# A change to a kernel

A Trainium2 kernel in raw Bass. Each change is traced through the code before it is run; then its result is given, and at the end why.

## The inputs

From the reference program:

~~~python
D_MODEL = 1024
BATCH = 1
SEQ = 512
DEPTH = 1
HEAD_DIM = 64
A_HEADS = 8
DIL_PATTERNS = ((128, 1), (512, 4), (2048, 16))
DIL_BLOCK = 128
B_HEADS = 8
B_KV_HEADS = 2
B_GROUP = B_HEADS // B_KV_HEADS
CMP_LEN = 32
CMP_STRIDE = 16
CMP_HIDDEN = 128
SEL_BLOCK = 64
SEL_TOPN = 16
SEL_Q_CHUNK = 64
CMP_OVERLAP = (1.0, 2.0, 2.0, 2.0, 1.0)
WIN_LEN = 512
WIN_BLOCK = 128
N_BRANCH = 3
REL_BUCKETS = 32
REL_MAX_DIST = 2048
N_HEADS_TOTAL = A_HEADS + B_HEADS
FFN_HIDDEN = ((-(-8 * D_MODEL // 3)) + 255) // 256 * 256
RMS_EPS = 1e-6
A_WIDTH = A_HEADS * HEAD_DIM
B_WIDTH = B_HEADS * HEAD_DIM
KV_WIDTH = B_KV_HEADS * HEAD_DIM
GATE_WIDTH = B_HEADS * N_BRANCH
IN_SPLITS = (A_WIDTH, A_WIDTH, A_WIDTH, B_WIDTH, KV_WIDTH, KV_WIDTH, KV_WIDTH, KV_WIDTH, KV_WIDTH, KV_WIDTH, GATE_WIDTH)
IN_WIDTH = sum(IN_SPLITS)
SCALE = HEAD_DIM ** -0.5
DEPTH_2 = 2
GRID_W = 64
CTX_LEN = 256
AXIS_DIM = HEAD_DIM // 2
ROPE_THETA = 10000.0
EPS = 1e-6
Q_BLOCK = 128
N_MOD = 6
GLA_HEADS = 4
def setup_inputs(seed=0):
    out = dict(first_inputs(seed))
    for name, value in second_inputs(seed + 1).items():
        if name != "x":
            out[name + "_2"] = value
    return out
def setup_inputs(seed=0):
    import zlib
    import numpy as np
    out = dict(_drawn_inputs(seed))
    spreads = {}
    factors = {'norm1_g': 4.904,
     'rel_bias': 3.523,
     'cmp_k_b1': 8.0,
     'cmp_v_b1': 5.941,
     'norm2_g': 3.127,
     'norm_mix_2': 5.705,
     'norm_ffn_2': 3.452,
     'gla_gate_b_2': 4.685,
     'gla_out_norm_2': 8.0,
     'att_q_norm_2': 8.0,
     'att_k_norm_2': 8.0,
     'swa_sink_2': 8.0,
     'swa_q_norm_2': 8.0,
     'swa_k_norm_2': 8.0,
     'router_group_b_2': 7.654,
     'router_expert_b_2': 7.583}
    for name, (base, spread) in spreads.items():
        noise = np.random.default_rng([zlib.crc32(name.encode()), seed]).standard_normal(out[name].shape)
        drawn = base * np.exp(spread * noise) if base else spread * noise
        out[name] = jnp.asarray(drawn.astype(out[name].dtype))
    for name, factor in factors.items():
        out[name] = (out[name] * factor).astype(out[name].dtype)
    return out
~~~

## The kernel

This version passes the check below. Parts that the changes do not touch are left out, as marked.

~~~python
from contextlib import ExitStack
import numpy as np
import concourse.bass as bass
from concourse import mybir
F32 = mybir.dt.float32
U8, U32, I32 = mybir.dt.uint8, mybir.dt.uint32, mybir.dt.int32
ALU = mybir.AluOpType
ACT = mybir.ActivationFunctionType
AXX = mybir.AxisListType.X
P = 128
D = 1024
DK = D // P
SEQ, CTX = 512, 256
ST, CT = SEQ // P, CTX // P
NT = ST + CT
# ... lines 16 to 19 left out
IN_W = 3 * 512 + 512 + 6 * 128 + 24
AQ, AK, AV, BQ = 0, 512, 1024, 1536
KC, VC, KSL, VSL, KW, VW, GL = (2048 + 128 * i for i in range(7))
CMP_LEN, CMP_STRIDE, CMP_HID = 32, 16, 128
NCMP = SEQ // CMP_STRIDE - 1
FFN = 2816
BUCKETS, MAX_DIST = 32, 2048
ROW = 640
# ... lines 28 to 33 left out
NEXP, NGRP, EXH = 16, 4, 256
# ... lines 35 to 38 left out
def _t5_bucket(dist):
    half = BUCKETS // 2
# ... lines 41 to 83 left out
class Tally:
    def __init__(self, sem):
        self.sem, self.total = sem, 0
    def reserve(self, n):
        base = self.total
        self.total += n
        return base
class Chain:
    def __init__(self, eng, sem):
        self.eng, self.sem, self.n = eng, sem, 0
# ... lines 94 to 99 left out
class Banks:
    def __init__(self, k, owners, first=0, count=8, lane=0):
        self.k, self.owners, self.first, self.count = k, owners, first, count
        self.full_sem, self.taken_sems = k.lanes[lane]
        self.full = self.full_sem.reserve(len(owners))
        self.base = {e: self.taken_sems[e].reserve(sum(o == e for o in owners)) for e in ("act", "dve")}
    def bank(self, u):
        return self.k.ps[:, self.first + u % self.count, :]
    def may_fill(self, pe, u):
        if u >= self.count:
            self.taken(pe, u - self.count)
    def taken(self, eng, v):
        o = self.owners[v]
        eng.wait_ge(self.taken_sems[o].sem, self.base[o] + self.owners[:v + 1].count(o))
    def filled(self, ins):
        ins.then_inc(self.full_sem.sem, 1)
    def await_full(self, eng, u):
        eng.wait_ge(self.full_sem.sem, self.full + u + 1)
    def take(self, u, ins):
        ins.then_inc(self.taken_sems[self.owners[u]].sem, 1)
# ... lines 120 to 122 left out
    def __init__(self, k):
        self.k = k
    def tensor(self, pe):
        pass
    def vector(self, dve, ch):
        pass
    def scalar(self, act, ch):
        pass
# ... lines 131 to 133 left out
    def __init__(self, k, *parts):
        super().__init__(k)
        self.parts = parts
    def tensor(self, pe):
        for s in self.parts:
            s.tensor(pe)
    def vector(self, dve, ch):
        for s in self.parts:
            s.vector(dve, ch)
    def scalar(self, act, ch):
        for s in self.parts:
            s.scalar(act, ch)
# ... lines 146 to 148 left out
def alternate(n):
    return ["act" if i % 2 else "dve" for i in range(n)]
class Ring:
    def __init__(self, k):
        self.k, self.loads, self.next = k, [], 0
        self.landed_at, self.count = [], [0] * SLOTS
# ... lines 155 to 160 left out
    def slot(self, n):
        return self.k.ring[:, n % SLOTS, :]
    def await_landed(self, pe, n):
        pe.wait_ge(self.k.landed[n % SLOTS], self.landed_at[n])
# ... lines 165 to 181 left out
def plan_columns(k, w, k0, kn, c0, cn):
    src = w[k0 * P:(k0 + kn) * P, c0:c0 + cn].rearrange("(c p) n -> p c n", p=P)
    return k.rg.plan([(lambda s: s[:, 0:kn * cn].rearrange("p (c n) -> p c n", c=kn), src)])
class Linear(Stage):
    def __init__(self, k, lhs, nk, w, width, tiles, take, owners=None, rows=P):
        super().__init__(k)
        self.lhs, self.tiles, self.take_fn, self.nk, self.rows = lhs, tiles, take, nk, rows
        self.blocks = []
        for c0 in range(0, width, 512):
            cn = min(512, width - c0)
            slots = [(k0, min(4, nk - k0), plan_columns(k, w, k0, min(4, nk - k0), c0, cn)) for k0 in range(0, nk, 4)]
            self.blocks.append((c0, cn, slots))
        n = len(self.blocks) * len(tiles)
        self.banks = Banks(k, owners or alternate(n))
    def tensor(self, pe):
        k, u0 = self.k, 0
        for c0, cn, slots in self.blocks:
# ... lines 199 to 215 left out
    def _take(self, eng, name, ch):
        u = 0
        for c0, cn, _ in self.blocks:
            for t in self.tiles:
                if self.banks.owners[u] == name:
                    self.banks.await_full(eng, u)
                    self.banks.take(u, self.take_fn(eng, name, ch, t, c0, cn, self.banks.bank(u)[:, 0:cn]))
                u += 1
    def vector(self, dve, ch):
        self._take(dve, "dve", ch)
    def scalar(self, act, ch):
        self._take(act, "act", ch)
def copy(eng, name, out, src, scale=None):
    if name == "act":
        return eng.activation(out, src, ACT.Copy, scale=1.0 if scale is None else scale)
    if scale is None:
        return eng.tensor_copy(out, src)
    return eng.tensor_scalar(out, src, scale, None, ALU.mult)
class Norm(Stage):
    def __init__(self, k, sets, banks=8):
        super().__init__(k)
        self.sets = sets
        self.tiles = [t for ts, _, _ in sets for t in ts]
        self.units = [(i, c) for i in range(len(sets)) for c in range(DK)]
        self.banks = Banks(k, alternate(len(self.units)), 0, banks)
        self.sq = k.norm_squares.reserve(len(self.tiles))
        self.rt = k.norm_roots.reserve(1)
        self.hn = k.norm_rows.reserve(len(self.tiles))
    def scalar(self, act, ch):
        k = self.k
        for i, t in enumerate(self.tiles):
            act.activation(k.HN[:, t, :], k.X[:, t, :], ACT.Square,
                           accum_out=k.ss[:, t:t + 1]).then_inc(k.norm_squares.sem, 1)
        act.wait_ge(k.norm_mean.sem, self.mean + 1)
        t0, t1 = self.tiles[0], self.tiles[-1] + 1
        act.activation(k.ss2[:, t0:t1], k.ss2[:, t0:t1], ACT.Sqrt).then_inc(k.norm_roots.sem, 1)
        self._take(act, "act")
# ... lines 253 to 273 left out
    def _take(self, eng, name):
# ... lines 275 to 289 left out
def norm_stage(k, sets, banks=8):
# ... lines 291 to 293 left out
class Transposes(Stage):
    def __init__(self, k, units):
        super().__init__(k)
        self.units = units
        self.banks = Banks(k, alternate(len(units)))
    def tensor(self, pe):
        for u, (src, rows, tiles, dst, scale) in enumerate(self.units):
            self.banks.may_fill(pe, u)
            for j, t in enumerate(tiles):
                last = pe.transpose(self.banks.bank(u)[0:rows, j * P:(j + 1) * P], src(t), self.k.ident[:, :])
            self.banks.filled(last)
    def _take(self, eng, name):
        for u, (src, rows, tiles, dst, scale) in enumerate(self.units):
            if self.banks.owners[u] == name:
                self.banks.await_full(eng, u)
                self.banks.take(u, copy(eng, name, dst, self.banks.bank(u)[0:rows, 0:len(tiles) * P], scale))
    def vector(self, dve, ch):
        self._take(dve, "dve")
    def scalar(self, act, ch):
        self._take(act, "act")
class PairAttention(Stage):
    def __init__(self, k, packs, width, off_p, off_t, sbufs, tbanks, loads=None, side=None):
# ... lines 316 to 319 left out
        self.units = [(pi, ui, u) for pi, pk in enumerate(packs) for ui, u in enumerate(pk["units"])]
# ... lines 321 to 323 left out
        owners, self.chunks, self.rb = [], [[] for _ in self.units], {}
# ... lines 325 to 348 left out
        self.add = k.packs_added.reserve(sum(not pk["first"] for pk in packs))
# ... lines 350 to 383 left out
    def tensor(self, pe):
        k, N = self.k, len(self.units)
        for i in range(N + 3):
            if i < N:
# ... lines 388 to 395 left out
                else:
                    n, at = u["n"], 0
                    half = n // 2 if n > 512 else 512
                    for kT, kn in u["keys"]:
                        done = 0
# ... lines 401 to 447 left out
                    for a in range(self.packs[pi]["tiles"]):
# ... lines 449 to 472 left out
                    m = 2 * self.packs[pi]["tiles"]
# ... lines 474 to 483 left out
                act.activation(self.raw(pi), self.split(pi, self.O(self.packs[pi]["tiles"] * P)),
                               ACT.Copy).then_inc(k.out_taken.sem, 1)
        if self.side:
            self.side.scalar_end(act)
    def _copies(self, eng, name, j):
        if not 0 <= j < len(self.units):
            return
        rows = NCMP if self.units[j][2]["cmp"] else P
        for c, h, b0, bn in self.chunks[j]:
            if self.t.owners[c] == name:
                self.t.await_full(eng, c)
# ... lines 495 to 498 left out
    def vector(self, dve, ch):
# ... lines 500 to 503 left out
        for i in range(N + 4):
            if i < N:
# ... lines 506 to 511 left out
                if i >= 2:
                    dve.wait_ge(k.psum_full.sem, self.t.full + self.chunks[i - 2][-1][0] + 1)
# ... lines 514 to 525 left out
                else:
                    for h in range(2):
                        c = 2 * ui + h
                        bias = u["bias"](h) if u["bias"] is not None else k.zeros[:, 0:n]
                        sink = self.packs[pi]["sink"]
# ... lines 531 to 535 left out
                    m = self.packs[pi]["tiles"]
# ... lines 537 to 541 left out
                if u.get("frees"):
                    dve.wait_ge(k.scores_topped.sem, self.s_top + 2 * i + 2)
                    dve.drain().then_inc(k.bias_used.sem, 1)
# ... lines 545 to 547 left out
            if pi is not None:
                pk = self.packs[pi]
                r = self.rb[pi]
                self.t.await_full(dve, r)
                dve.wait_ge(k.out_taken.sem, self.o_out + pi + 1)
                raw = self.raw(pi)
                self.t.take(r, dve.tensor_tensor(raw, self.split(pi, self.t.bank(r)[:, 0:pk["tiles"] * P]), raw, ALU.mult))
                self.t.taken(dve, r)
                dve.drain().then_inc(k.packs_scaled.sem, 1)
            pi = self.ended(i - 1)
            if pi is not None:
                pk = self.packs[pi]
                m = 2 * pk["tiles"]
# ... lines 561 to 571 left out
                if pk["gate"] is not None:
# ... lines 573 to 575 left out
                    ins = dve.tensor_tensor(rd3, rd3, pk["gate"], ALU.mult)
                ins.then_inc(k.recips_done.sem, 1)
            self._copies(dve, "dve", i - 1)
    def gpsimd(self, pool, ch):
# ... lines 580 to 583 left out
        for q, heads in enumerate(self.loads):
# ... lines 585 to 588 left out
            for h, src in enumerate(heads):
                pool.dma_start(k.bias[:, q % 2, h, :], src).then_inc(k.bias_landed[q % 2].sem, 16)
# ... lines 591 to 599 left out
class Load(Stage):
    def __init__(self, k, pairs):
        super().__init__(k)
        self.pairs = pairs
        self.base = k.small_landed.reserve(16 * len(pairs))
    def gpsimd(self, pool, ch):
        for dst, src in self.pairs:
            pool.dma_start(dst, src).then_inc(self.k.small_landed.sem, 16)
        pool.wait_ge(self.k.small_landed.sem, self.base + 16 * len(self.pairs))
class ModStart(Stage):
    def __init__(self, k):
        super().__init__(k)
        self.clear = k.step_done.reserve(1)
    def vector(self, dve, ch):
        k = self.k
        dve.memset(k.sc[:, :, :], 0.0).then_inc(k.step_done.sem, 1)
        ch.step(dve.memset(k.modb, 0.0))
    def scalar(self, act, ch):
# ... lines 618 to 628 stand in the diff
        self.k, self.dram, self.bank, self.hooks = k, dram, bank, hooks
        n = len(self.ROUNDS)
        self.slots = []
        for i, (l, r) in enumerate(self.ROUNDS):
            for c in range(DK):
                src = A["mod_w_2"][l][c * P:(c + 1) * P, 2048 * r:2048 * (r + 1)]
# ... lines 635 to 642 left out
        self.turned, self.taken = k.mods_turned.reserve(n), k.mods_taken.reserve(n)
# ... lines 644 to 652 left out
    def tensor(self, pe, hook):
# ... lines 654 to 658 left out
        for i, c in self.steps(hook):
            if c < DK:
                n = self.slots[DK * i + c]
                if c == 0 and i:
                    pe.wait_ge(k.mods_taken.sem, self.taken + i)
                k.rg.await_landed(pe, n)
# ... lines 665 to 669 left out
                else:
                    last.then_inc(k.mods_full.sem, 1)
                    pe.drain().then_inc(k.weights_used, 1)
# ... lines 673 to 677 left out
    def vector(self, dve, ch, hook):
# ... lines 679 to 681 left out
        for i, c in self.steps(hook):
# ... lines 683 to 690 left out
            elif c == DK:
                dve.wait_ge(k.mods_turned.sem, self.turned + i + 1)
# ... lines 693 to 695 left out
                if r == 2:
                    dve.wait_ge(k.mods_taken.sem, self.taken + i + 1)
# ... lines 698 to 714 left out
class BiasRows(Stage):
    def __init__(self, k, table, hot, buf):
        super().__init__(k)
        self.table, self.hot, self.buf = table, hot, buf
        self.banks = Banks(k, ["dve"] * 4, 6, 2, lane=1)
        self.units = [(s, c0, min(512, ROW - c0)) for s in range(2) for c0 in (0, 512)]
    def tensor(self, pe):
        for u, (s, c0, cn) in enumerate(self.units):
            self.banks.may_fill(pe, u)
            self.banks.filled(pe.matmul(self.banks.bank(u)[0:8, 0:cn], self.table[:, 8 * s:8 * s + 8],
                                        self.hot[:, s, c0:c0 + cn], start=True, stop=True))
    def vector(self, dve, ch):
        for u, (s, c0, cn) in enumerate(self.units):
            self.banks.await_full(dve, u)
            self.banks.take(u, dve.tensor_copy(self.buf[:, s, c0:c0 + cn], self.banks.bank(u)[0:8, 0:cn]))
class BiasSpread(Stage):
    def __init__(self, k, buf, dram, spread):
        super().__init__(k)
        self.buf, self.dram, self.spread = buf, dram, spread
        self.stored = k.small_landed.reserve(16)
    def gpsimd(self, pool, ch):
        pool.dma_start(self.dram.rearrange("(a h) n -> h a n", a=2), self.buf).then_inc(self.k.small_landed.sem, 16)
        pool.wait_ge(self.k.small_landed.sem, self.stored + 16)
        rows = bass.AP(tensor=self.dram.tensor, offset=self.dram.offset, ap=[[ROW, 16], [0, P], [1, ROW]])
        pool.dma_start(self.spread, rows).then_inc(self.k.bias_spread, 16)
class Compress(Stage):
# ... lines 741 to 743 left out
        self.slots = []
# ... lines 745 to 754 left out
        self.hid = k.cmphid
    def tensor(self, pe):
        k = self.k
        for i in range(2):
            pe.wait_ge(k.step_done.sem, self.blk_ready + i + 1)
            for half in range(2):
                n = self.slots[2 * i + half]
                k.rg.await_landed(pe, n)
                w = k.rg.slot(n).rearrange("p (l h) -> p l h", l=16)
# ... lines 764 to 770 stand in the diff
        pe.wait_ge(k.gates_done.sem, self.hid_done + 2)
        for g in range(2):
            last = pe.matmul(k.ps[64 * g:64 * g + 64, 4, 0:NCMP], k.w2[:, 0, :], self.hid[:, 0, g * NCMP:(g + 1) * NCMP],
                             start=True, stop=True)
        last.then_inc(k.psum_full.sem, 1)
        for g in range(2):
# ... lines 777 to 783 stand in the diff
            pos = k.posT[:, :].unsqueeze(1)
# ... lines 785 to 790 stand in the diff
        dve.tensor_copy(k.vcmp[0:NCMP, :], k.ps[0:NCMP, 5, 0:2 * HD])
    def scalar(self, act, ch):
        k = self.k
# ... lines 794 to 815 stand in the diff
        self.zw, self.parts, self.tmp, self.rope = zw, parts, tmp, rope
        self.asked = k.norm_mean.reserve(len(parts))
        self.got = k.norm_roots.reserve(len(parts))
    def scalar(self, act, ch):
        k = self.k
        for i in range(len(self.parts)):
            act.wait_ge(k.norm_mean.sem, self.asked + i + 1)
            self.scalar_part(act, i)
# ... lines 824 to 827 left out
    def vector(self, dve, ch):
        k = self.k
        for i in range(len(self.parts)):
            self.vector_part(dve, ch, i)
# ... lines 832 to 834 left out
        for tiles, c0, heads, groups in self.parts[i:i + 1]:
# ... lines 836 to 873 left out
class OddIn(Stage):
    def __init__(self, k, lhs, w, gains, tmp, rope):
        super().__init__(k)
        self.lhs = lhs
        allt, seq = list(range(NT)), list(range(ST))
        self.blocks = [(c0, cn, ts, [plan_columns(k, w, k0, 4, c0, cn) for k0 in (0, 4)])
                       for c0, cn, ts in ((OK_, 256, allt), (OQ, 512, seq), (OQ + 512, 512, seq))]
        self.units = [(b, t) for b, x in enumerate(self.blocks) for t in x[2]]
        self.banks = Banks(k, ["act"] * len(self.units))
# ... lines 883 to 885 left out
    def tensor(self, pe):
        k = self.k
        for u, (b, t) in enumerate(self.units):
            c0, cn, ts, slots = self.blocks[b]
            if t == ts[0]:
                for s in slots:
                    k.rg.await_landed(pe, s)
# ... lines 893 to 897 left out
            if t == ts[-1]:
                pe.drain().then_inc(k.weights_used, 2)
    def scalar(self, act, ch):
        k = self.k
        z = k.Zb(OD_W)
        for u, (b, t) in enumerate(self.units):
            c0, cn = self.blocks[b][0:2]
            self.banks.await_full(act, u)
# ... lines 906 to 913 left out
    def vector(self, dve, ch):
        for i in range(len(self.heads.parts)):
            self.banks.taken(dve, NT - 1 + i)
            self.heads.vector_part(dve, ch, i)
class RowNorm(Stage):
    def __init__(self, k, tiles, gain):
        super().__init__(k)
        self.tiles, self.gain = tiles, gain
        self.sq = k.norm_squares.reserve(len(tiles))
        self.mean = k.norm_mean.reserve(1)
        self.rt = k.norm_roots.reserve(1)
    def scalar(self, act, ch):
        k = self.k
        for t in self.tiles:
            act.activation(k.HN[:, t, :], k.X[:, t, :], ACT.Square,
                           accum_out=k.ss[:, t:t + 1]).then_inc(k.norm_squares.sem, 1)
        act.wait_ge(k.norm_mean.sem, self.mean + 1)
        n = len(self.tiles)
        act.activation(k.ss2[:, 0:n], k.ss2[:, 0:n], ACT.Sqrt).then_inc(k.norm_roots.sem, 1)
# ... lines 933 to 942 left out
class EvenIn(Stage):
# ... lines 944 to 947 left out
        self.heads, self.pairs = heads, pairs
# ... lines 949 to 952 left out
        self.blocks = [(c0, cn, [plan_columns(k, w, k0, 4, c0, cn) for k0 in (0, 4)])
                       for c0, cn in ((EQ, 512), (EK, 256), (GV, 512), (GR, 512))]
# ... lines 955 to 964 left out
        self.at = {x: n for n, x in enumerate(keys)}
# ... lines 966 to 971 left out
    def half(self, x, h, side):
# ... lines 973 to 975 left out
    def tensor(self, pe):
# ... lines 977 to 983 left out
        pe.drain().then_inc(k.weights_used, 2)
# ... lines 985 to 1030 left out
    def units(self, pe, n):
        k = self.k
        for x in range(self.unit, self.unit + n):
            b, t = x // NT, x % NT
            c0, cn, slots = self.blocks[b]
# ... lines 1036 to 1098 left out
        before = [self.ORDER[d].index(t) for d in range(2)]
# ... lines 1100 to 1120 left out
        for i, (src, dst, ts, scale) in enumerate(self.pairs):
# ... lines 1122 to 1126 left out
    def head_copies(self, act, which):
        for i in which:
            src, dst, ts, scale = self.pairs[i]
# ... lines 1130 to 1142 left out
        ch.step(act.activation(k.gE, k.gE, ACT.Exp, scale=-1.0))
        ch.wait()
        act.activation(k.gE, k.gE, ACT.Ln, bias=1.0).then_inc(k.gla_logs.sem, 1)
# ... lines 1146 to 1156 left out
        act.activation(k.gKD, k.gKD, ACT.Exp, scale=1.0 / 16.0).then_inc(k.gla_exp.sem, 1)
        act.activation(k.gQD, k.gb, ACT.Exp, scale=1.0 / 16.0).then_inc(k.gla_exp.sem, 1)
# ... lines 1159 to 1188 left out
        act.activation(x, x, ACT.Exp, scale=1.0 / 16.0).then_inc(k.gla_exp.sem, 1)
    def copies(self, act, n):
        z = self.k.Zb(EV_W)
        for x in range(self.copied, self.copied + n):
            b, t = x // NT, x % NT
            c0, cn, _ = self.blocks[b]
# ... lines 1195 to 1263 left out
    def score_copies(self, dve, lv):
        k = self.k
        for v in range(NT):
# ... lines 1267 to 1270 left out
            if lv < 0:
                eye = k.ident[:, :].unsqueeze(1).to_broadcast((P, 4, P))
                ins = dve.scalar_tensor_tensor(acc, ps, 2.0, eye, ALU.mult, ALU.mult)
# ... lines 1274 to 1292 left out
    def state_sums(self, dve, ch, i):
        k = self.k
        for d in range(2):
# ... lines 1296 to 1301 left out
            for p in range(2):
                ins = dve.scalar_tensor_tensor(k.gS[:, d, i, p, :], k.gS[:, d, i - 1, p, :], k.gdecay[:, d, p * NT + t:p * NT + t + 1],
# ... lines 1304 to 1341 left out
    def __init__(self, k, pairs):
        super().__init__(k)
        self.pairs = pairs
        self.base = k.gate_rows.reserve(16 * len(pairs))
    def gpsimd(self, pool, ch):
        for dst, src in self.pairs:
            pool.dma_start(dst, src).then_inc(self.k.gate_rows.sem, 16)
    def vector(self, dve, ch):
        dve.wait_ge(self.k.gate_rows.sem, self.base + 16 * len(self.pairs))
# ... lines 1351 to 1353 left out
        self.l, self.tiles, self.rows_out = l, tiles, rows
        self.banks = Banks(k, ["dve"] * len(tiles), 0, 6)
        self.rows = Banks(k, ["act"] * (2 * len(tiles)), 6, 2, lane=1)
# ... lines 1357 to 1365 left out
        for dst, src in loads:
# ... lines 1367 to 1459 left out
    def __init__(self, k, n):
        super().__init__(k)
        self.n, self.m = n, pairs_bound(n * P)
        self.banks = Banks(k, ["dve"] * 3)
        self.hot = k.step_done.reserve(2)
        self.ready = k.lists_ready.reserve(1)
# ... lines 1466 to 1488 left out
        either, rank, before, tmp = (x[:, 0:n, :] for x in (mo.either, mo.rank, mo.prior, mo.tmp))
        at, at_pair, at_row = (x[:, 0:2 * n] for x in (mo.at, mo.at_pair, mo.at_row))
# ... lines 1491 to 1540 left out
    def __init__(self, k, l, A, router, dispatch, gu_full, y_full):
        self.k, self.w, self.gu_full, self.y_full = k, A["experts"][l], gu_full, y_full
        self.n0 = k.rg.lend(self)
        self.freed, self.lists = router.freed, dispatch.ready
        uses = [len(range(a, NEXP, PLACES)) for a in range(PLACES)]
        self.gu_landed = [t.reserve(32 * n) for t, n in zip(k.gu_landed, uses)]
        self.down_landed = [t.reserve(16 * n) for t, n in zip(k.down_landed, uses)]
        self.ready = k.experts_ready.reserve(2 * NEXP)
# ... lines 1549 to 1580 left out
    def columns(self, e, j, c0, n=512):
        return self.k.places[:, bass.ds(e % PLACES, 1), j, c0:c0 + n].rearrange("p o n -> p (o n)")
class Experts(Stage):
    def __init__(self, k, l, A, router, dispatch, rows, y):
        super().__init__(k)
        self.m, self.rows, self.y, self.router = dispatch.m, rows, y, router
# ... lines 1587 to 1608 left out
    def tensor(self, pe):
        k, w, m = self.k, self.w, self.m
        ps, mo = k.ps, k.mo
# ... lines 1612 to 1635 left out
        before = None
# ... lines 1637 to 1661 left out
        pe.drain().then_inc(k.weights_used, SLOTS)
# ... lines 1663 to 1665 left out
    def scalar(self, act, ch):
        k, mo, ps = self.k, self.k.mo, self.k.ps
# ... lines 1668 to 1692 left out
        def step(b, p, final):
# ... lines 1694 to 1700 left out
            act.activation(mo.silu[:, p, :], ps[:, p, 0:EXH], ACT.Silu).then_inc(self.silu_ready[0], 1)
# ... lines 1702 to 1707 left out
            act.activation(mo.hidT[:, p].rearrange("p c n -> p (c n)"), ps[:, 4 + 3 * p, 0:EXH], ACT.Copy).then_inc(self.hid_out[0], 1)
# ... lines 1709 to 1721 left out
    def vector(self, dve, ch):
        k, mo, ps = self.k, self.k.mo, self.k.ps
# ... lines 1724 to 1746 left out
        def step(b, p, final):
# ... lines 1748 to 1754 left out
            dve.tensor_tensor(mo.hid[:, p, :], ps[:, p, EXH:2 * EXH], mo.silu[:, p, :], ALU.mult).then_inc(self.hid_ready[0], 1)
# ... lines 1756 to 1772 left out
class Combine(Stage):
    def __init__(self, k, tiles, y, out=None):
        super().__init__(k)
        self.tiles, self.y, self.out = tiles, y, out
        n = len(tiles)
        self.stored = k.out_stored.reserve(16 * n if out is not None else 0)
        self.landed = [k.x_landed[p].reserve(32 * ((n + 1 - p) // 2)) for p in range(2)]
        self.half = k.half_done.reserve(n)
        self.done = k.both_done.reserve(n)
    def gpsimd(self, pool, ch):
        k, mo = self.k, self.k.mo
        for i, t in enumerate(self.tiles):
            if i >= 2:
                pool.wait_ge(k.both_done.sem, self.done + i - 1)
# ... lines 1787 to 1792 left out
    def scalar(self, act, ch):
        k, mo = self.k, self.k.mo
        for i, t in enumerate(self.tiles):
            self.rows_landed(act, i)
            if i >= 2:
                act.wait_ge(k.both_done.sem, self.done + i - 1)
            act.activation(mo.sum[:, i % 2, :], mo.yg[:, i % 2, 0, :], ACT.Identity,
                           scale=mo.weight[:, 0, i:i + 1]).then_inc(k.half_done.sem, 1)
# ... lines 1801 to 1805 left out
    def store(self, act, i):
        act.wait_ge(self.k.both_done.sem, self.done + i + 1)
        t = self.tiles[i]
        act.dma_start(self.out[t * P:(t + 1) * P, :], self.k.X[:, t, :]).then_inc(self.k.out_stored.sem, 16)
    def vector(self, dve, ch):
        k, mo = self.k, self.k.mo
        for i, t in enumerate(self.tiles):
            self.rows_landed(dve, i)
            dve.wait_ge(k.half_done.sem, self.half + i + 1)
            g = k.gatebc[:, 0 if t < ST else 1, :]
            acc = mo.sum[:, i % 2, :]
            ch.step(dve.scalar_tensor_tensor(acc, mo.yg[:, i % 2, 1, :], mo.weight[:, 1, i:i + 1], acc, ALU.mult, ALU.add))
            ch.wait()
# ... lines 1819 to 1828 stand in the diff
            for k0 in (0, 4):
                parts = [((lambda s, i=i: s.rearrange("p (c a n) -> p c a n", c=4, a=2)[:, :, i, :]),
# ... lines 1831 to 1870 stand in the diff
        k = K()
        def sb(name, shape, dt=F32):
            return ctx.enter_context(nc.sbuf_tensor(name, shape, dt))
        def sem(name):
            return ctx.enter_context(nc.semaphore(name))
        def tally(name):
            return Tally(sem(name))
        wide = sb("wide", [P, SLOTS * SLOT + DK * NT * P])
        k.ring = wide[:, 0:SLOTS * SLOT].rearrange("p (s n) -> p s n", s=SLOTS)
        k.HT = wide[:, SLOTS * SLOT:SLOTS * SLOT + DK * NT * P].rearrange("p (c n) -> p c n", c=DK)
        k.places = wide[:, 0:PLACES * 3 * SLOT].rearrange("p (a j n) -> p a j n", a=PLACES, j=3)
        k.X = sb("X", [P, NT, D])
        k.Z = sb("Z", [P, NT * EV_W])
        k.T = sb("T", [P, 22 * 512])
        k.ps = ctx.enter_context(nc.psum_tensor("ps", [P, 8, 512], F32))
        k.ident = sb("ident", [P, P])
        k.cmpmask = sb("cmpmask", [P, ST, NCMP])
        k.cmpvalid = sb("cmpvalid", [P, ST])
# ... lines 1889 to 1917 left out
        def Zb(w):
            n = min(NT, NT * EV_W // w)
            return k.Z[:, 0:n * w].rearrange("p (t w) -> p t w", w=w)
        k.Zb = Zb
        T = k.T
        k.HN = T[:, 0:NT * D].rearrange("p (t n) -> p t n", n=D)
        qkT = T[:, 0:14 * SEQ].rearrange("p (b n) -> p b n", n=SEQ)
        k.bias = k.Z[:, 4 * IN_W:4 * IN_W + 2048].rearrange("p (b h n) -> p b h n", b=2, h=2)
# ... lines 1926 to 1933 stand in the diff
        def g4(x):
            return x.rearrange("p (d a n) -> p d a n", d=2, a=2)
        xflat = k.X[:, :, :].rearrange("p t n -> p (t n)")
# ... lines 1937 to 1943 left out
        k.gQD, k.gKD = k.gLR
        k.gkh = T[:, 3072:6144].rearrange("p (d t a n) -> p d t a n", d=2, t=NT, a=2)
        k.gS = T[:, 0:2560].rearrange("p (d i a n) -> p d i a n", d=2, i=5, a=2)
# ... lines 1947 to 1958 stand in the diff
        mo = k.mo = K()
        at = [0]
        def zb(size, pattern=None, **dims):
            x = k.Z[:, at[0]:at[0] + size]
# ... lines 1963 to 1986 left out
        k.weights_used = sem("weights_used")
# ... lines 1988 to 2003 left out
        k.down_landed = [tally(f"down_landed_{i}") for i in range(PLACES)]
        k.gu_copied, k.down_copied = ({n: tally(f"{w}_copied_by_{n}") for n in ("scalar", "vector")} for w in ("gate_up", "down"))
        k.places_free, k.experts_ready = tally("places_free"), tally("experts_ready")
        k.moe_sems = {n: tally("moe_" + n) for n in ("x_transposed", "x_out_act", "x_out_dve", "gu_full", "silu_ready", "hid_ready",
                                                     "hid_transposed", "hid_out", "y_full", "y_out_act", "y_out_dve")}
        k.x_landed = [tally(f"rows_landed_{p}") for p in range(2)]
# ... lines 2010 to 2016 stand in the diff
        k.lanes = [(tally(f"psum_full_{i}"), {"act": tally(f"psum_taken_by_scalar_{i}"), "dve": tally(f"psum_taken_by_vector_{i}")})
                   for i in range(3)]
        k.psum_full = k.lanes[0][0]
        dve_order, act_order, pool_order = sem("vector_order"), sem("scalar_order"), sem("gpsimd_order")
        k.rg = Ring(k)
# ... lines 2022 to 2029 left out
        pairs = [(k.cmpmask[:, :, :], C["cmpmask"]), (k.cmpvalid[:, :], C["cmpvalid"]),
# ... lines 2031 to 2033 left out
                 (k.ggain[:, :], bc(A["gla_out_norm_2"], GDV)), (k.sink[:, :], bc(A["swa_sink_2"], SWA_HEADS)),
                 (k.w2[:, 0, :], A["cmp_k_w2"][0]), (k.w2[:, 1, :], A["cmp_v_w2"][0]), *[(k.gw[32 * j:32 * j + 32, :, :], A["gw"]) for j in range(4)]]
        for i, n in enumerate(("att_q_norm_2", "att_k_norm_2", "swa_q_norm_2", "swa_k_norm_2")):
            pairs.append((k.hgain[:, i, :], bc(A[n], HD)))
        for l in range(2):
            pairs += [(k.rw[:, l, :, 0:4], A["router_group_w_2"][l].rearrange("(c p) n -> p c n", p=P)),
# ... lines 2040 to 2046 stand in the diff
        def gain(i):
            return lambda c: k.gains[:, i, c:c + 1]
        def hT(c, t):
            return k.HT[:, c, t * P:(t + 1) * P]
        def to_z(w, off=0):
            z = k.Zb(w)
            return lambda eng, name, ch, t, c0, cn, ps: copy(eng, name, z[:, t, off + c0:off + c0 + cn], ps)
        def cols(z, c, n=P):
            return lambda t: z[:, t, c:c + n]
        def head_pair(z, c0, r):
# ... lines 2057 to 2072 stand in the diff
        def causal(q, kk, vcol, q0):
            return [dict(cmp=False, n=(i + 1) * P, q=lambda h, i=i: qkT[64 * h:64 * h + 64, q, i * P:(i + 1) * P],
                         keys=[(lambda h: qkT[64 * h:64 * h + 64, kk, :], (i + 1) * P)],
                         bias=lambda h, i=i: k.bias[:, q0 % 2, h, 384 - i * P:512],
# ... lines 2077 to 2084 left out
        for rr in range(4):
            gates = [k.gate3[:, :, 3 * rr + b:3 * rr + b + 13:12] for b in range(3)]
            base = dict(tiles=ST, out=k.HT[:, 4 + rr, 0:SEQ], sink=None, load=len(loads))
# ... lines 2088 to 2097 left out
        def mixT_units(w, starts, tiles):
            zz = k.Zb(w)
            return [(cols(zz, c0), P, ts, k.HT[:, c, cols_of(ts)], None) for c, c0 in enumerate(starts)
                    for ts in ([t for t in tiles if t < ST], [t for t in tiles if t >= ST]) if ts]
        def residual(eng, name, ch, t, c0, cn, ps):
            x = k.X[:, t, c0:c0 + cn]
            return eng.tensor_tensor(x, ps, x, ALU.add)
# ... lines 2105 to 2113 stand in the diff
        def mod_sets(l, w, both):
            m = (0, 3)[w]
            def col(buf, r, at):
                return lambda c: buf[:, at + c, r:r + 1]
# ... lines 2118 to 2121 left out
        def gated_take(gates):
            def fn(eng, name, ch, t, c0, cn, ps):
# ... lines 2124 to 2129 left out
                return eng.drain()
# ... lines 2131 to 2150 left out
        pairs = []
# ... lines 2152 to 2180 left out
        for rr in range(8):
# ... lines 2182 to 2191 left out
            packs.append(dict(units=us, tiles=ST, first=True, out=k.HT[:, rr, 0:SEQ], gate=None,
                              sink=lambda h, rr=rr: k.sink[:, 8 * h + rr:8 * h + rr + 1], sinks=k.sink[:, rr:rr + 9:8]))
# ... lines 2194 to 2196 left out
        def meet(eng, i):
            eng.drain().then_inc(k.stage_done, 1)
# ... lines 2199 to 2201 left out
        def _(sp):
            k.rg.fill(sp)
        @block.tensor
        def _(pe):
# ... lines 2206 to 2209 left out
        def _(dve):
# ... lines 2211 to 2215 left out
        def _(act):
# ... lines 2217 to 2221 left out
        def _(pool):
# ... lines 2223 to 2264 left out
def build(nc, inputs):
    arrays, A, C = {}, {}, {}
    for dst, src, tag in ((A, lay_out(inputs), "in"), (C, shape_constants(), "const")):
        for n, v in src.items():
            arrays[f"{tag}_{n}"] = v
            dst[n] = nc.dram_tensor(f"{tag}_{n}", v.shape, mybir.dt.from_np(v.dtype), kind="ExternalInput").ap()
    out = nc.dram_tensor("out_x", (1, SEQ, D), F32, kind="ExternalOutput").ap()
    scratch = {"bias": nc.dram_tensor("bias_rows", (16, ROW), F32, kind="Internal").ap(),
               "spread": nc.dram_tensor("bias_spread", (16, P, ROW), F32, kind="Internal").ap(),
               "h": [nc.dram_tensor(f"moe_rows_{l}", (n * P, D), F32, kind="Internal").ap() for l, n in enumerate((NT, ST))],
               "y": [nc.dram_tensor(f"moe_out_{l}", (pairs_bound(n * P), P, D), F32, kind="Internal").ap()
                     for l, n in enumerate((NT, ST))],
               "away": nc.dram_tensor("rows_away", (NT * P, D), F32, kind="Internal").ap(),
               "mods": nc.dram_tensor("mod_rows", (2, 2, 6144), F32, kind="Internal").ap()}
    stages = two_blocks(nc, A, C, out, scratch)
    return arrays, stages
def kernel(**inputs):
# ... lines 2282 to 2284 left out
    arrays, _ = build(nc, inputs)
    r = run_bass_kernel_spmd(nc, [arrays], core_ids=[0])
    return r.results[0]["out_x"]
~~~

## The check

Each version is built for the chip and then run in the instruction-level simulator with its race detector on. The run must end, and the outputs must be finite and agree with the reference within bounds. A version can fail by a data race, a semaphore race, a deadlock, NaN or inf, wrong values, a read of memory that it has not written, or a refusal by the build. The simulator fills memory that was never written with NaN and refuses most reads of bytes that still belong to an earlier tile.

## Change 1, to the kernel above

~~~diff
--- before.py
+++ after.py
@@ -618,11 +618,6 @@
         k = self.k
         act.wait_ge(k.step_done.sem, self.clear + 1)
         act.activation(k.sc[:, :, 0:2], k.cc[:, :, :], ACT.Silu).then_inc(k.mods_ready, 1)
-class Masks(Stage):
-    def vector(self, dve, ch):
-        k = self.k
-        dve.tensor_scalar(k.sink[:, :], k.sink[:, :], -1.0, None, ALU.mult)
-        dve.tensor_copy(k.glamask[:, :, :], k.maskf)
 class ModSteps:
     ROUNDS = [(l, r) for l in range(2) for r in range(3)]
     def __init__(self, k, A, dram, bank, hooks):
@@ -764,7 +759,7 @@
                 for l in range(16):
                     for g in range(2):
                         ll = 16 * half + l
-                        last = pe.matmul(k.ps[:, 2 * i + g, 0:NCMP], w[64 * g:64 * g + 64, l, :],
+                        last = pe.matmul(k.ps[:, 4 + 2 * i + g, 0:NCMP], w[64 * g:64 * g + 64, l, :],
                                          self.blk[i][64 * g:64 * g + 64, :, ll], start=(ll == 0), stop=(ll == 31))
                 k.rg.released(last)
             pe.drain().then_inc(k.psum_full.sem, 1)
@@ -777,7 +772,7 @@
             last = pe.matmul(k.ps[0:NCMP, 5, g * HD:(g + 1) * HD], self.hid[:, 1, g * NCMP:(g + 1) * NCMP], k.w2[:, 1, :],
                              start=True, stop=True)
         last.then_inc(k.psum_full.sem, 1)
-    def vector(self, dve, ch):
+    def blocks(self, dve):
         k = self.k
         for i in range(2):
             c16 = self.raw[i].rearrange("p (c l) -> p c l", l=CMP_STRIDE)
@@ -785,6 +780,8 @@
             dve.tensor_tensor(self.blk[i][:, :, 0:16], c16[:, 0:NCMP, :], pos[:, :, 0:16].to_broadcast((P, NCMP, 16)), ALU.add)
             dve.tensor_tensor(self.blk[i][:, :, 16:32], c16[:, 1:NCMP + 1, :], pos[:, :, 16:32].to_broadcast((P, NCMP, 16)), ALU.add)
             dve.drain().then_inc(k.step_done.sem, 1)
+    def taken(self, dve):
+        k = self.k
         dve.wait_ge(k.psum_full.sem, self.kc_full + 1)
         dve.tensor_copy(k.kcmp[:, :], k.ps[:, 4, 0:NCMP])
         dve.wait_ge(k.psum_full.sem, self.kc_full + 2)
@@ -794,22 +791,79 @@
         for i in range(2):
             act.wait_ge(k.psum_full.sem, self.hid_full + i + 1)
             for g in range(2):
-                act.activation(self.hid[:, i, g * NCMP:(g + 1) * NCMP], k.ps[:, 2 * i + g, 0:NCMP],
+                act.activation(self.hid[:, i, g * NCMP:(g + 1) * NCMP], k.ps[:, 4 + 2 * i + g, 0:NCMP],
                                ACT.Gelu_apprx_tanh, bias=k.b1[:, i:i + 1])
             act.drain().then_inc(k.gates_done.sem, 1)
-class Sigmoids(Stage):
-    def __init__(self, k):
+class InProjection(Stage):
+    READY, INSIDE = 2, 3
+    def __init__(self, k, w, blocks, load, compress):
         super().__init__(k)
-        self.done = k.step_done.reserve(1)
+        self.slots, self.units, self.load = [], [], load
+        for b, items in enumerate(blocks):
+            c0, cn = items[0][1], sum(x[2] for x in items)
+            self.slots.append((cn, [plan_columns(k, w, k0, 4, c0, cn) for k0 in (0, 4)]))
+            for kind, at, n, dst, scale in items:
+                self.units += [(b, kind, at - c0, n, t, dst, scale) for t in (range(ST) if kind == "rows" else [0])]
+            if b == self.INSIDE:
+                self.compress = compress()
+        owners = ["act" if dst is None else x for x, (*_, dst, _) in zip(alternate(len(self.units)), self.units)]
+        self.banks = Banks(k, owners, 0, 4, lane=1)
+        self.gated = k.step_done.reserve(1)
+    def last_of(self, b):
+        return max(u for u, x in enumerate(self.units) if x[0] == b)
+    def tensor(self, pe):
+        k = self.k
+        for u, (b, kind, at, n, t, _, _) in enumerate(self.units):
+            cn, slots = self.slots[b]
+            if u == 0 or self.units[u - 1][0] != b:
+                for s in slots:
+                    k.rg.await_landed(pe, s)
+            self.banks.may_fill(pe, u)
+            for c in range(DK):
+                w = k.rg.slot(slots[c // 4])[:, 0:4 * cn].rearrange("p (c n) -> p c n", c=4)[:, c % 4, at:at + n]
+                if kind == "turned":
+                    last = pe.matmul(self.banks.bank(u), w, k.HT[:, c, 0:SEQ], start=(c == 0), stop=(c == DK - 1))
+                else:
+                    last = pe.matmul(self.banks.bank(u)[:, 0:n], k.HT[:, c, t * P:(t + 1) * P], w,
+                                     start=(c == 0), stop=(c == DK - 1))
+            self.banks.filled(last)
+            if u == self.last_of(b):
+                pe.drain().then_inc(k.weights_used, 2)
+                if b == self.INSIDE:
+                    self.compress.tensor(pe)
+    def _take(self, eng, name, u):
+        z = self.k.Zb(IN_W)
+        b, kind, at, n, t, dst, scale = self.units[u]
+        if self.banks.owners[u] != name:
+            return
+        self.banks.await_full(eng, u)
+        if kind == "turned":
+            self.banks.take(u, copy(eng, name, dst, self.banks.bank(u), scale))
+        else:
+            self.banks.take(u, copy(eng, name, z[:, t, scale:scale + n], self.banks.bank(u)[:, 0:n]))
     def scalar(self, act, ch):
         k = self.k
+        for u, x in enumerate(self.units):
+            self._take(act, "act", u)
+            if u == self.last_of(self.INSIDE):
+                self.compress.scalar(act, ch)
         act.activation(k.gate3[:, :, :], k.Zb(IN_W)[:, :, GL:GL + 24], ACT.Sigmoid).then_inc(k.step_done.sem, 1)
     def vector(self, dve, ch):
         k = self.k
-        dve.wait_ge(k.step_done.sem, self.done + 1)
+        for u, x in enumerate(self.units):
+            self._take(dve, "dve", u)
+            if u == self.last_of(self.READY):
+                dve.wait_ge(k.small_landed.sem, self.load.base + 16 * len(self.load.pairs))
+                self.banks.taken(dve, 0)
+                self.banks.taken(dve, 1)
+                self.compress.blocks(dve)
+            if u == self.last_of(self.INSIDE):
+                self.compress.taken(dve)
+        dve.tensor_scalar(k.sink[:, :], k.sink[:, :], -1.0, None, ALU.mult)
+        dve.tensor_copy(k.glamask[:, :, :], k.maskf)
+        dve.wait_ge(k.step_done.sem, self.gated + 1)
         g = k.gate3[:, :, :].rearrange("p t (h b) -> p t h b", b=3)[:, :, :, 0]
-        v = k.cmpvalid[:, :].unsqueeze(2).to_broadcast((P, ST, 8))
-        dve.tensor_tensor(g, g, v, ALU.mult)
+        dve.tensor_tensor(g, g, k.cmpvalid[:, :].unsqueeze(2).to_broadcast((P, ST, 8)), ALU.mult)
 class HeadNorm(Stage):
     def __init__(self, k, zw, parts, tmp, rope):
         super().__init__(k)
@@ -1819,10 +1873,10 @@
             ch.step(dve.tensor_tensor(acc, acc, g, ALU.mult))
             ch.wait()
             dve.tensor_tensor(k.X[:, t, :], k.X[:, t, :], acc, ALU.add).then_inc(k.both_done.sem, 1)
-class Gated(Stage):
-    def __init__(self, k, blocks, tiles):
+class GatedTurned(Stage):
+    def __init__(self, k, blocks, rhs, n, out):
         super().__init__(k)
-        self.tiles = tiles
+        self.rhs, self.n, self.out = rhs, n, out
         self.slots = []
         for pair in blocks:
             s = []
@@ -1831,40 +1885,36 @@
                           w[k0 * P:(k0 + 4) * P, :].rearrange("(c p) n -> p c n", p=P)) for i, w in enumerate(pair)]
                 s.append(k.rg.plan(parts))
             self.slots.append(s)
-        n = self.n = len(blocks) * len(tiles)
-        self.gu = Banks(k, ["dve"] * n)
-        self.silu = k.silu_done.reserve(n)
+        self.chunks = 2 * len(blocks)
+        self.gu = Banks(k, ["act", "dve"] * self.chunks)
     def tensor(self, pe):
-        k, T = self.k, len(self.tiles)
-        for i in range(self.n):
-            j, t = i // T, self.tiles[i % T]
-            s = self.slots[j]
-            if i % T == 0:
+        k = self.k
+        for u in range(2 * self.chunks):
+            s, half, which = self.slots[u // 4], u // 2 % 2, u % 2
+            if u % 4 == 0:
                 k.rg.await_landed(pe, s[0])
                 k.rg.await_landed(pe, s[1])
-            self.gu.may_fill(pe, i)
+            self.gu.may_fill(pe, u)
             for c in range(DK):
-                w = k.rg.slot(s[c // 4]).rearrange("p (c n) -> p c n", c=4)
-                last = pe.matmul(self.gu.bank(i), k.HT[:, c, t * P:(t + 1) * P], w[:, c % 4, :],
-                                 start=(c == 0), stop=(c == DK - 1))
+                w = k.rg.slot(s[c // 4]).rearrange("p (c a n) -> p c a n", c=4, a=2)[:, c % 4, which, half * P:(half + 1) * P]
+                last = pe.matmul(self.gu.bank(u)[:, 0:self.n], w, self.rhs(c), start=(c == 0), stop=(c == DK - 1))
             self.gu.filled(last)
-            if i % T == T - 1:
+            if u % 4 == 3:
                 pe.drain().then_inc(k.weights_used, 2)
     def scalar(self, act, ch):
         k = self.k
-        for i in range(self.n):
-            self.gu.await_full(act, i)
+        for i in range(self.chunks):
+            self.gu.await_full(act, 2 * i)
             if i >= 2:
-                self.gu.taken(act, i - 2)
-            act.activation(k.silub[:, i % 2, :], self.gu.bank(i)[:, 0:EXH], ACT.Silu).then_inc(k.silu_done.sem, 1)
+                self.gu.taken(act, 2 * i - 3)
+            self.gu.take(2 * i, act.activation(k.silub[:, i % 2, 0:self.n], self.gu.bank(2 * i)[:, 0:self.n], ACT.Silu))
     def vector(self, dve, ch):
-        k, T = self.k, len(self.tiles)
-        for i in range(self.n):
-            j, t = i // T, self.tiles[i % T]
-            self.gu.await_full(dve, i)
-            dve.wait_ge(k.silu_done.sem, self.silu + i + 1)
-            self.gu.take(i, dve.tensor_tensor(k.Zb(FFN)[:, t, j * EXH:(j + 1) * EXH], self.gu.bank(i)[:, EXH:2 * EXH],
-                                              k.silub[:, i % 2, :], ALU.mult))
+        k = self.k
+        for i in range(self.chunks):
+            self.gu.await_full(dve, 2 * i + 1)
+            self.gu.taken(dve, 2 * i)
+            self.gu.take(2 * i + 1, dve.tensor_tensor(self.out(i), self.gu.bank(2 * i + 1)[:, 0:self.n],
+                                                      k.silub[:, i % 2, 0:self.n], ALU.mult))
 def two_blocks(nc, A, C, out, scratch):
     ctx = ExitStack()
     with ctx:
@@ -1926,8 +1976,8 @@
         k.zeros = T[:, 9984:10752]
         k.tmp = T[:, 0:2304]
         band = T[:, 10240:11136]
-        k.cmpblk = lambda i: T[:, 8192 + i * 992:8192 + (i + 1) * 992].rearrange("p (n l) -> p n l", l=32)
-        k.cmphid = T[:, 10176:10300].rearrange("p (a n) -> p a n", a=2)
+        k.cmpblk = lambda i: Zb(IN_W)[:, i, 0:992].rearrange("p (n l) -> p n l", l=32)
+        k.cmphid = Zb(IN_W)[:, 3, 0:124].rearrange("p (a n) -> p a n", a=2)
         rawT = T[:, 7168:8192].rearrange("p (a n) -> p a n", a=2)
         def g3(x):
             return x.rearrange("p (a n) -> p a n", a=2)
@@ -1947,12 +1997,12 @@
         k.gO = xflat[:, 3072:6144].rearrange("p (t n) -> p t n", t=NT)
         k.gjunk = T[:, 9216:9728].rearrange("p (h n) -> p h n", h=GH)
         evenrope = T[:, 10752:11264].rearrange("p (t a n) -> p t a n", t=ST, a=2)
-        k.silub = T[:, 6144:6656].rearrange("p (a n) -> p a n", a=2)
+        k.silub = k.Z[:, 0:1024].rearrange("p (a n) -> p a n", a=2)
         k.gatebc = T[:, 8192:10240].rearrange("p (a n) -> p a n", a=2)
         k.gtmp = T[:, 0:512]
         hidT = T[:, :].rearrange("p (c n) -> p c n", n=SEQ)
         rowgain = k.Z[:, 4 * FFN:4 * FFN + D]
-        k.maskf = T[:, 9472:10368].rearrange("p (l n) -> p l n", l=7)
+        k.maskf = Zb(IN_W)[:, 2, 0:896].rearrange("p (l n) -> p l n", l=7)
         k.modb = k.HT[:, 4:6, SEQ:NT * P]
         k.sc = k.HT[:, 6, SEQ:NT * P].rearrange("p (c n) -> p c n", n=32)
         k.modrow = k.Z[:, 4 * IN_W + 2048:4 * IN_W + 2560]
@@ -2010,7 +2060,6 @@
         k.y_stored = [tally(f"y_stored_{p}") for p in range(2)]
         k.out_stored = tally("out_stored")
         k.half_done, k.both_done = tally("half_done"), tally("both_done")
-        k.silu_done = tally("silu_done")
         k.mods_ready = sem("mods_ready")
         k.mods_full, k.mods_added, k.mods_turned, k.mods_taken, k.mods_stored = (
             tally("mods_" + n) for n in ("full", "added", "turned", "taken", "stored"))
@@ -2040,7 +2089,7 @@
                       (k.rw[:, l, :, 4:20], A["router_expert_w_2"][l].rearrange("(c p) n -> p c n", p=P)),
                       (k.rb[:, l, 0:4], bc(A["router_group_b_2"], 4, 4 * l)),
                       (k.rb[:, l, 4:20], bc(A["router_expert_b_2"], 16, 16 * l))]
-        bias_rows = T[0:8, 7440:7440 + 2 * ROW].rearrange("p (a n) -> p a n", a=2)
+        bias_rows = T[0:8, 8192:8192 + 2 * ROW].rearrange("p (a n) -> p a n", a=2)
         seq, allt, ctxt = list(range(ST)), list(range(NT)), list(range(ST, NT))
         def cols_of(ts):
             return slice(ts[0] * P, (ts[-1] + 1) * P)
@@ -2057,16 +2106,20 @@
             return cols(z, c0 + r * P)
         scale = HD ** -0.5
         add(Together(k, norm_stage(k, [(seq, gain(0), None)], 6), BiasRows(k, table, hot, bias_rows)))
-        add(Together(k, ModStart(k), BiasSpread(k, bias_rows, scratch["bias"], scratch["spread"]), Load(k, pairs),
-                     Linear(k, hT, DK, A["w_in"][0], IN_W, seq, to_z(IN_W))))
         z = k.Zb(IN_W)
-        units = [(cols(z, AQ + b * P), P, seq, qkT[:, b, :], scale) for b in range(4)]
-        units += [(cols(z, AK + b * P), P, seq, qkT[:, 4 + b, :], None) for b in range(4)]
-        units += [(head_pair(z, BQ, r), P, seq, qkT[:, 8 + r, :], scale) for r in range(4)]
-        units += [(cols(z, KSL), P, seq, qkT[:, 12, :], None), (cols(z, KW), P, seq, qkT[:, 13, :], None),
-                  (cols(z, KC), P, seq, rawT[:, 0, :], None), (cols(z, VC), P, seq, rawT[:, 1, :], None)]
-        add(Together(k, Masks(k), Transposes(k, units)))
-        add(Together(k, Compress(k, A, rawT[:, 0, :], rawT[:, 1, :]), Sigmoids(k)))
+        def turned(at, dst, scale=None):
+            return ("turned", at, P, dst, scale)
+        def rows(at, n, mine=False):
+            return ("rows", at, n, None if mine else z, at)
+        blocks = [[turned(KC, rawT[:, 0, :]), turned(VC, rawT[:, 1, :]), turned(KSL, qkT[:, 12, :]), rows(VSL, P)],
+                  [turned(KW, qkT[:, 13, :]), rows(VW, P + 24, True)],
+                  [turned(AQ + b * P, qkT[:, b, :], scale) for b in range(4)],
+                  [turned(AK + b * P, qkT[:, 4 + b, :]) for b in range(4)],
+                  [rows(AV, 512)],
+                  [turned(BQ + b * P, qkT[:, 8 + b, :], scale) for b in range(4)]]
+        small = Load(k, pairs)
+        add(Together(k, ModStart(k), BiasSpread(k, bias_rows, scratch["bias"], scratch["spread"]), small,
+                     InProjection(k, A["w_in"][0], blocks, small, lambda: Compress(k, A, rawT[:, 0, :], rawT[:, 1, :]))))
         def bias_of(h):
             return bass.AP(tensor=scratch["spread"].tensor, offset=scratch["spread"].offset + h * P * ROW + 127,
                            ap=[[ROW - 1, P], [1, 512]])
@@ -2105,9 +2158,8 @@
         add(Linear(k, hT, DK, A["w_out"][0], D, seq, residual, ["dve"] * 8))
         add(norm_stage(k, [(seq, gain(1), None)]))
         wg, wu = A["w_gate"][0], A["w_up"][0]
-        add(Gated(k, [(wg[:, j * EXH:(j + 1) * EXH], wu[:, j * EXH:(j + 1) * EXH]) for j in range(FFN // EXH)], seq))
-        zf = k.Zb(FFN)
-        add(Transposes(k, [(cols(zf, c * P), P, seq, hidT[:, c, :], None) for c in range(FFN // P)]))
+        add(GatedTurned(k, [(wg[:, j * EXH:(j + 1) * EXH], wu[:, j * EXH:(j + 1) * EXH]) for j in range(FFN // EXH)],
+                        lambda c: k.HT[:, c, 0:SEQ], SEQ, lambda i: hidT[:, i, :]))
         add(Together(k, Load(k, [(rowgain, bc(A["norm_f_g"], D))]),
                      Linear(k, lambda c, t: hidT[:, c, t * P:(t + 1) * P], FFN // P, A["w_down"][0], D, seq, residual, ["dve"] * 8)))
         add(RowNorm(k, seq, rowgain))
~~~

### Trace

1. The hunks, in the diff's order:
   - `Masks` is removed. Its two DVE ops (`k.sink`, `k.glamask`) return at the end of `InProjection.vector`.
   - `Compress` moves its hidden products from PSUM banks 0-3 to 4-7. Its vector part splits into `blocks` and `taken`.
   - `Sigmoids` is replaced by `InProjection`: banks 0-3 on lane 1, with its own ring plans and a `step_done` reservation.
   - `Gated` becomes `GatedTurned`: 44 units over 8 banks, `silub`, output straight to `hidT`; `silu_done` is gone.
   - `k.cmpblk`, `k.cmphid` and `k.maskf` move from T into Z; `k.silub` moves to `Z[:, 0:1024]`.
   - `bias_rows` moves from T column 7440 to 8192.
   - The stage list: `small = Load(k, pairs)` is a named object built before the `Together` that holds `ModStart`, `BiasSpread`, `small` and `InProjection`. Three old stages vanish.
   - The FFN calls `GatedTurned`, without the later `Transposes`.

2. Input columns. IN_W = 1536+512+768+24 = 2840. KC, VC, KSL, VSL are 2048, 2176, 2304, 2432, so block 0 is contiguous with width 512. Block 1 starts at KW = 2560 with width 128+152 = 280 and ends at 2840. The other blocks are 512 wide. A plan of 4*512 = 2048 fits the ring slot as the old plans did. BQ with r gives `BQ + r*P`, which matches `head_pair`. The columns close.

3. Unit list and banks. Block 0 gives units 0-6, block 1 gives 7-11, block 2 gives 12-15, block 3 gives 16-19, block 4 gives 20-23, and block 5 gives 24-27. Unit 0 is owned by dve and unit 1 by act. Unit 4 refills bank 0 and `may_fill(4)` waits for unit 0's owner; unit 15 (bank 3) waits for unit 11 (act); unit 27 waits for unit 23. For "rows" items, `scale` holds the absolute column, so `z[:, t, scale:scale + n]` is right. Gate rows have `dst` None and go to act, so the Sigmoid follows its own engine's copies of units 8-11. That read-after-write on ScalarE is covered by the wait inside `compress.scalar`.

4. Could the ring order differ from PE's order? `compress()` is called when `b == self.INSIDE`, right after block 3's plans. PE runs `self.compress.tensor(pe)` right after block 3's last unit. The two orders agree, and `drain` credits 2 slots per block.

5. `step_done`. Construction order: `ModStart` takes 1, `Compress` takes its `blk_ready` counts inside `InProjection`, then `gated` takes 1. Increments: the DVE memset, the two DVE drains in `blocks`, then act's Sigmoid. Act reaches the Sigmoid only after `compress.scalar`, whose `hid_full` waits depend on PE having passed `blk_ready`. Reservation order equals increment order, so this count closes.

6. `small_landed` is the other counter, and here the construction order changed. Before, the arguments of `Together` were evaluated left to right: `BiasSpread` reserved first and `Load` second. Now `small = Load(k, pairs)` comes first. Let the tally stand at B and let L = len(pairs). Then `self.base = k.small_landed.reserve(16 * len(pairs))` gives base = B. `BiasSpread` is built afterwards, and `self.stored = k.small_landed.reserve(16)` gives stored = B + 16L.

   Is the issue order changed to match? The parts are still `ModStart(k), BiasSpread(...), small, InProjection`. `Together.gpsimd` is among the left-out lines; the printed `tensor`, `vector` and `scalar` walk `self.parts` in order. With that order, Pool runs `BiasSpread.gpsimd` first: the `bias_rows` store adds 16, so the semaphore reaches B + 16. Pool then executes `pool.wait_ge(self.k.small_landed.sem, self.stored + 16)`, that is, B + 16L + 16.

7. Who supplies the missing 16L? Only `Load.gpsimd` for `small`: `pool.dma_start(dst, src).then_inc(self.k.small_landed.sem, 16)`. Those L transfers stand behind the wait on the same Pool stream. L is well above zero, as the printed pairs include masks, gains, sinks and router weights. The printed `Load` and `BiasSpread` both add to this tally on Pool, and a later stage cannot supply counts past this wait. The semaphore stays at B + 16 for ever.

8. Do the other engines stall too? DVE, after unit 15 (`last_of(READY)`), waits for `self.load.base + 16 * len(self.load.pairs)` = B + 16L. The value stays at B + 16, so for L > 1 this is never met. PE can fill only until a bank owned by DVE is not taken, and it also needs `blk_ready`. Act stalls on `hid_full`. The whole stage stops.

9. Does anything fail earlier, in the stages before? `bias_rows` is now `T[0:8, 8192:9472]`. HN spans T 0-6143, and `band` starts at 10240. The placement of `table` and `hot` is in left-out lines, so overlap with them cannot be decided. The move itself has a reason: `rawT` (7168-8191) is now written while the spread store may still be reading, and the old 7440 would overlap it.

10. Other memory before the stall. `qkT` spans T 0-7167 and its writes start after the norm stage. `maskf` at Z tile 2, columns 0-895, `cmpblk` at tiles 0 and 1, columns 0-991, and `cmphid` at tile 3 lie below AV = 1024, and no "rows" item writes there. `modb` and `sc` use HT columns from 512, while the projection reads HT 0-511. No race shows before the stall. Compress in banks 4-7 is disjoint from the projection's 0-3. Its bank 4 reuse for `kcmp` follows `hid_done + 2`.

11. `GatedTurned`, briefly. There are 44 units and 22 chunks; `hidT[:, i, :]` for i = 0..21 fills T's 22*512 exactly. At i = 2 act waits for unit 1, at i = 21 for unit 39: the DVE op that read the same `silub` half. DVE waits for act's take of unit 2i before reading it. Unit 43 goes to bank 3 after unit 35 is taken. Act and DVE read different banks, and each DVE op has one PSUM input. Hidden column j*256 + half*128 equals i*128. The order and the operands hold.

12. Weighing. The deciding fault is the swapped reservation in step 6: Pool waits for counts that its own later instructions must produce. It is met on every schedule, early in the third stage, and no certain fault precedes it. The reservation also mislabels which increments meet `small.base + 16L`, which could be a semaphore race, but that threshold is not reached. The one unseen line is Pool's order in `Together`; the printed siblings go by `parts`. The forecast is a hang on `small_landed`.

Verdict before the run: it deadlocks (chance of passing: 4 in 100).

### Result

The version deadlocked.

~~~text
DeadlockException: Deadlock detected!
simulate(): machine quiescent with 7 timeline(s) still parked — deadlock:
  Core 0: PL waits for an instruction of its own.
  Core 0: PL is stuck at I-19776 (DMACopy, kernel.py:734): small_landed (Sem110) is 112 and must be >= 544. PL I-19777 (DMACopy, kernel.py:607) would add 16, but comes 1 instruction after this wait, on the same engine; 44 more instructions would add to it.
  Core 0: PE is stuck at I-1154 (EventSemaphore, just before kernel.py:762): step_done (Sem109) is 1 and must be >= 2. DVE I-12048 (Drain, just before kernel.py:780) would add 1, but comes 3 instructions after I-12045, where DVE is stuck; 14 more instructions would add to it.
  Core 0: ACT is stuck at I-16478 (Activation, kernel.py:794): psum_full_0 (Sem174) is 8 and must be >= 9. PE I-1220 (Drain, just before kernel.py:762) would add 1, but comes 65 instructions after I-1154, where PE is stuck; 541 more instructions would add to it.
  Core 0: SP is stuck at I-79 (DMACopy, kernel.py:177): weights_used (Sem106) is 8 and must be >= 9. PE I-1186 (Matmult, kernel.py:762) would add 1, but comes 32 instructions after I-1154, where PE is stuck; 99 more instructions would add to it.
  Core 0: DVE is stuck at I-12045 (EventSemaphore, just before kernel.py:780): small_landed (Sem110) is 112 and must be >= 528. PL I-19777 (DMACopy, kernel.py:607) would add 16, but comes 1 instruction after I-19776, where PL is stuck; 44 more instructions would add to it.
~~~

## Trying a fix

Step 6 found this fault. The message fits B = 96 and L = 27: Pool holds 112, `BiasSpread` asks 96 + 432 + 16 = 544, and DVE asks `small.base` + 432 = 528. The repair must reserve in Pool's issue order, `BiasSpread` before `small`; reordering construction keeps the issue order.

~~~diff
--- before.py
+++ after.py
@@ -2118,6 +2118,7 @@
                   [rows(AV, 512)],
                   [turned(BQ + b * P, qkT[:, 8 + b, :], scale) for b in range(4)]]
+        spread = BiasSpread(k, bias_rows, scratch["bias"], scratch["spread"])
         small = Load(k, pairs)
-        add(Together(k, ModStart(k), BiasSpread(k, bias_rows, scratch["bias"], scratch["spread"]), small,
+        add(Together(k, ModStart(k), spread, small,
                      InProjection(k, A["w_in"][0], blocks, small, lambda: Compress(k, A, rawT[:, 0, :], rawT[:, 1, :]))))
         def bias_of(h):
~~~

`stored` becomes 96, so Pool's wait is for 112, which its own store meets. `small.base` becomes 112, and both Pool and DVE wait for 544 = 112 + 432, after all 27 loads. No `step_done` reservation moves. What remains is what the hang hid: the overlapped projection and compression, the buffers moved into Z, and `GatedTurned` in full. Their printed waits close, but left-out lines could still hold a race. Chance of passing: 84 in 100.

The patched version passed the check.

The patched version passed, which confirms the cause; the figures 112 and 544 are worked out from the first run's messages, and the passing run prints no counts. It was not run on a chip. The patch cures the fault: only the order of construction changes, the order of issue stays, and no overlap and no part of the change is given up. The run met no race in the moved buffers, the overlapped projection or `GatedTurned`, but it tested none of those hunks alone.

## Why change 1 failed

Counts on a running tally must be reserved in the order in which the stages issue them: a wait for at least a count takes in everything reserved before it. The rule comes from `Tally.reserve` and the waits that add to its base. Before the change, both stages were built inside the argument list of `Together`, which Python evaluates left to right, in run order.

A chip would hang too (not run): the Trainium skill's page on debugging hangs names unsatisfiable semaphore waits as a cause.

The trace in hindsight. Steps 6 and 7 decided it, and they hold. Step 6 rested on the left-out `Together.gpsimd`; the message settles it, since the spread's second transfer waits just before the first transfer of `small`. In step 8, its two possibilities for PE resolve to `blk_ready`: `step_done` is 1 and must be 2. Step 9 left the places of `table` and `hot` open. The patched version keeps the rest of the change, so the check accepts that, along with the memory moves of step 10 and `GatedTurned` of step 11.

To carry over. When a stage object that reserves counts on a running tally is pulled out into a name, compare the order of construction with the order in which the stages issue on the queue, and recompute every wait threshold on that tally.
